# A change to a kernel

A Trainium2 kernel in raw Bass. Each change is traced through the code before it is run; then its result is given, and at the end why.

## The inputs

From the reference program:

~~~python
D_MODEL = 1024
BATCH = 1
SEQ = 2048
DEPTH = 1
DEC_BATCH = 8
DEC_SEQ = 16
PAST_LEN = 1024
CHUNK = 64
D_MIX = D_MODEL
D_A = D_MIX // 2
A_GROUPS = 4
A_GROUP_DIM = D_A // A_GROUPS
GMLP_CHUNK = 128
D_B = D_MIX - D_A
B_HEADS = 8
B_HEAD_DIM = D_B // B_HEADS
CONV_WIDTH = 4
LRU_C = 8.0
N_GROUPS = 4
EXPERTS_PER_GROUP = 8
N_EXPERTS = N_GROUPS * EXPERTS_PER_GROUP
TOP_K_INNER = 2
D_EXPERT = D_MODEL // 2
MOE_BLOCK = 128
EPS = 1e-6
kernel_name = "hymba_gmlp_rglru_hier_moe_stream_step"
~~~

The reference program's inputs, by name, type and shape:

~~~text
x_prompt: float32 [1, 2048, 1024]
x_sample: float32 [8, 16, 1024]
state_conv: float32 [1, 8, 3, 512]
state_rglru: float32 [1, 8, 512]
norm1_g: float32 [1, 1024]
w_in: float32 [1, 1024, 2048]
gmlp_ln_g: float32 [1, 512]
gmlp_ln_b: float32 [1, 512]
gmlp_w_s: float32 [1, 4, 128, 128]
gmlp_b_s: float32 [1, 4, 128]
conv_w: float32 [1, 4, 512]
conv_b: float32 [1, 512]
lru_w_a: float32 [1, 8, 64, 64]
lru_b_a: float32 [1, 8, 64]
lru_w_x: float32 [1, 8, 64, 64]
lru_b_x: float32 [1, 8, 64]
lru_lambda: float32 [1, 512]
w_out: float32 [1, 1024, 1024]
norm2_g: float32 [1, 1024]
router_group_w: float32 [1, 1024, 4]
router_group_b: float32 [1, 4]
router_expert_w: float32 [1, 1024, 32]
router_expert_b: float32 [1, 32]
expert_w_gate: float32 [1, 32, 1024, 512]
expert_w_up: float32 [1, 32, 1024, 512]
expert_w_down: float32 [1, 32, 512, 1024]
final_norm_g: float32 [1024]
~~~

## The kernel

This version passes the check below. Parts that the changes do not touch are left out, as marked.

~~~python
from contextlib import ExitStack
import concourse.bass as bass
from concourse import mybir
ALU = mybir.AluOpType
ACT = mybir.ActivationFunctionType
AX = mybir.AxisListType
F32 = mybir.dt.float32
U32 = mybir.dt.uint32
I32 = mybir.dt.int32
BF16 = mybir.dt.bfloat16
P = 128
D = 1024
KD = D // P
DA = 512
NC = DA // P
GT = 2
G = GT * P
SEQ = 2048
NPG = SEQ // G
STREAMS, FRAMES = 8, 16
NTOK = SEQ + STREAMS * FRAMES
NTILE = NTOK // P
TAPS = 4
NG, EPG = 4, 8
NE = NG * EPG
DE = 512
KE = DE // P
SIZES = (180, 156, 140, 132, 128)
CH = SIZES[0]
HF = CH // 2
# ... lines 31 to 33 left out
NW = NE + 1
# ... lines 35 to 39 left out
RG = 4
# ... lines 41 to 86 left out
def squares(g, what, t):
    if what == "in":
        if isinstance(g, int) and g == 0:
            return t
        return (g - 1) * 2 * GT + GT + t
    if isinstance(g, int) and g >= NPG - 1:
        return (NPG - 1) * 2 * GT + GT + 1 + (g - NPG + 1) * GT + t
    return g * 2 * GT + 2 * GT + t
def hymba_step(nc, a):
    with ExitStack() as ctx:
        def sb(name, shape, dt=F32):
            return ctx.enter_context(nc.sbuf_tensor(name, shape, dt))
        def sem(name):
            return ctx.enter_context(nc.semaphore(name))
# ... lines 101 to 109 left out
        rows_m = sb("rows_sb", [P, 2, GT, D])
        xa, xr = rows_m[:, 0], rows_m[:, 1]
        h2T = sb("h2T", [P, KD, P])
        cols_m = sb("cols_sb", [P, 2, KD, G])
        hT, catT = cols_m[:, 0], cols_m[:, 1]
        h2 = catT.rearrange("p k n -> p (k n)").rearrange("p (t d) -> p t d", t=GT)
# ... lines 116 to 125 left out
        g1b = sb("g1b", [P, D])
        g2b = sb("g2b", [P, D])
        lngb = sb("lngb", [P, DA])
        lnbb = sb("lnbb", [P, DA])
        bsb = sb("bsb", [P, NC, P])
        wsT = sb("wsT", [P, NC, P])
        wsTs = sb("wsTs", [P, NC, P])
# ... lines 133 to 138 stand in the diff
        ones = sb("ones", [P, len(SIZES) * NW])
        cw = sb("cw", [P, NC, TAPS])
        cb = sb("cb", [P, NC])
# ... lines 142 to 150 left out
        rstd = sb("rstd", [P, RG])
# ... lines 152 to 154 left out
        gl = sb("gl", [P, GT, 8])
        el = sb("el", [P, GT, NE])
# ... lines 157 to 160 left out
        mk = sb("mk", [P, GT, NG])
        ein = sb("ein", [P, GT, EPG])
        hot = sb("hot", [P, GT, 2, NE])
        picked = sb("picked", [P, GT, NE], BF16)
# ... lines 165 to 169 left out
        rk = sb("rk", [P, NE])
# ... lines 171 to 177 left out
        nch = sb("nch", [P, len(SIZES), NW])
        cend = sb("cend", [P, len(SIZES), NW])
        n = len(SIZES) * NW
        by_size = gS[:].rearrange("p a b -> p (a b)")[:, 0:5 * n].rearrange("p (x k e) -> p x k e", x=5, e=NW)
# ... lines 182 to 190 stand in the diff
        idx_y = sb("idx_y", [HF, 2, 2], U32)
        idx_a = sb("idx_a", [HF, 2, 1], U32)
        tok2 = sb("tok2", [HF, 2, 2])
        offy = sb("offy", [HF, 2, 1])
        far = sb("far", [HF, 2, 1])
        o = KD * DE
        wg_e = [x.rearrange("p (k f) -> p k f", k=KD) for x in (w_in[:, 0:o], w_in[:, 3 * o:4 * o])]
        wu_e = [x.rearrange("p (k f) -> p k f", k=KD)
# ... lines 199 to 204 left out
        yfin = [gate_f[0:HF, 2 * DW:2 * DW + D], xcT[0:HF].rearrange("p a b -> p (a b)")]
        o = 0
        xTm = w_out[:, o:o + KD * CH].rearrange("p (k h n) -> p k h n", k=KD, h=2)
        o += KD * CH
# ... lines 209 to 212 left out
        yT = w_out[:, o:o + KD * CH].rearrange("p (k n) -> p k n", k=KD)
        o += KD * CH
        ysb = w_out[0:HF, o:o + 2 * DW].rearrange("p (h d) -> p h d", h=2)
        o += 2 * DW
        junk = w_out[0:HF, o:o + D]
        g1row = vn[0:1].rearrange("p t d -> p (t d)")
        none_yet = aT.rearrange("p a b -> p (a b)")[:, 2 * CH:2 * CH + NTILE * (DW - D)]
# ... lines 220 to 224 left out
        g1_loaded = sem("g1_loaded")
        g1row_loaded = sem("g1row_loaded")
        xb_loaded = sem("xb_loaded")
# ... lines 228 to 233 stand in the diff
        const_dma = sem("const_dma")
        const_dve = sem("const_dve")
        const_pool = sem("const_pool")
# ... lines 237 to 241 left out
        sq_ready = sem("sq_ready")
# ... lines 243 to 260 left out
        h2_ready = [sem(f"h2_ready{t}") for t in range(GT)]
# ... lines 262 to 275 left out
        plan_ready = sem("plan_ready")
        w_loaded = [[sem(f"w_loaded{i}{x}") for x in ("gu", "d")] for i in range(2)]
        ix_loaded = sem("ix_loaded")
        xg_loaded = sem("xg_loaded")
        sg_ready = sem("sg_ready")
        nx_loaded = sem("nx_loaded")
# ... lines 282 to 303 left out
        def wait_full(eng, seg, it, job):
            eng.wait_ge(psum_full[JOBS.bank(seg, job)], JOBS.before(seg, it, job) + 1)
            return ps[JOBS.bank(seg, job)]
# ... lines 307 to 309 left out
        def wait_out(eng, seg, it, job):
            eng.wait_ge(psum_read[JOBS.bank(seg, job)], JOBS.before(seg, it, job) + 1)
        def full(seg, job):
            return psum_full[JOBS.bank(seg, job)]
        def read(seg, job):
            return psum_read[JOBS.bank(seg, job)]
# ... lines 316 to 327 left out
        def _(sp):
# ... lines 329 to 343 left out
            for dst, src in early:
                sp.dma_start(dst, src).then_inc(conv_loaded, 16)
# ... lines 346 to 353 left out
            sp.dma_start(g1b[:], a["norm1_g"].broadcast_to([P, D])).then_inc(g1_loaded, 16)
# ... lines 355 to 363 left out
            for dst, src in small:
                sp.dma_start(dst, src).then_inc(const_dma, 16)
# ... lines 366 to 373 left out
            wait_full(sp, "start", 0, "xT3")
# ... lines 375 to 378 left out
            for q in range(4):
                sp.dma_start(tv[q], tinit[0:NE * CPE // 4].rearrange("p n t -> p (n t)")).then_inc(table_ready, 16)
# ... lines 381 to 383 left out
            sp.dma_start(acc.rearrange("(n p) d -> p n d", p=P)[:, :, D:],
                         none_yet.rearrange("p (n d) -> p n d", d=DW - D)).then_inc(table_ready, 16)
            def quarter(i, j):
                return a["w_out"].rearrange("(k p) n -> p k n", p=P)[:, 4 * i:4 * i + 4, j * BANK:(j + 1) * BANK]
            def load_q(s, src):
                sp.dma_start(w_q[s], src).then_inc(wo_loaded[s], 16)
# ... lines 390 to 403 left out
            def rows(dst, g, t):
                n = g * GT + t
                return dst[0:NTOK].rearrange("(n p) d -> n p d", p=P)[bass.ds(n, 1)].rearrange("a p d -> p (a d)")
            def group(seg, it, g, nxt, tiles):
                for t in range(nxt):
                    if t == 0:
                        wait_full(sp, seg, it, "xT3")
                    load_x(g + 2, t, xa, xa_loaded)
                def store_x1(t, job):
                    wait_out(sp, seg, it, job)
                    sp.dma_start(rows(acc, g, t)[:, 0:D], xr[:, t]).then_inc(acc_stored[t], 16)
# ... lines 415 to 436 left out
                for t in range(tiles):
                    sp.wait_ge(h2_ready[t], g + 1)
                    sp.dma_start(rows(h2_rows, g, t), h2[:, t]).then_inc(h2_stored[t], 16)
            def next_xr(seg, it, g, tiles):
                for t in range(tiles):
                    sp.wait_ge(h2_stored[t], 16 * g)
# ... lines 443 to 448 stand in the diff
                group("loop", g - 1, g, GT, GT)
            next_xr("loop", NPG - 3, NPG - 2, GT)
            group("loop", NPG - 3, NPG - 2, 1, GT)
# ... lines 452 to 457 left out
            next_xr("last", 0, NPG, 1)
            sp.wait_ge(vn_ready, GT * NPG + 1)
            sp.dma_start(a["v_s"], vn[:, 0]).then_inc(state_out, 16)
            wait_out(sp, "last", 0, "xb1")
# ... lines 462 to 465 left out
            wait_full(sp, "last", 0, "u1")
            def gate_up(e, i):
                for dst, src in ((wg_e[i], a["w_gate"]), (wu_e[i], a["w_up"])):
                    sp.dma_start(dst, src.rearrange("e (k p) f -> e p k f", p=P)[bass.ds(e, 1)]
# ... lines 470 to 477 left out
            sp.dma_start(g1b[:], a["final_g"].broadcast_to([P, D])).then_inc(fg_loaded, 16)
            sp.wait_ge(acc_stored[0], 16 * (NPG + 1))
            sp.wait_ge(h2_stored[0], 16 * (NPG + 1))
            wait_out(sp, "plan", 0, "plan")
            chunks = sp.value_load(plan[0:1, 2 * P + len(SIZES) - 1:2 * P + len(SIZES)], min_val=2 * len(SIZES), max_val=P - 2)
# ... lines 483 to 487 left out
            with sp.Fori(2, chunks, 2) as q:
                for i in range(2):
                    e = expert(q + i)
                    wait_full(sp, "chunk", q + i - 2, f"gu{KE - 1}")
                    gate_up(e, i)
                    wait_full(sp, "chunk", q + i - 2, f"y{KD // 2 - 1}")
# ... lines 494 to 500 left out
        def _(pool):
# ... lines 502 to 504 left out
            nc.gpsimd.memset(ident[:], 0.0).then_inc(pool_link, 1)
# ... lines 506 to 525 left out
            def root(col, n):
                pool.wait_ge(sq_ready, n + 1)
# ... lines 528 to 574 left out
            with pool.Fori(1, NPG - 1) as g:
# ... lines 576 to 582 left out
            def gather():
                for h in range(2):
                    pool.indirect_dma_start(xg[:, h, :], None, h2_rows,
                                            bass.IndirectOffsetOnAxis(ap=idx_in[:, h, 0:1], axis=0),
                                            bounds_check=NTOK - 1, oob_is_err=False).then_inc(xg_loaded, 16)
            load_index_at(0, idx_in, ix_loaded)
            load_index_at(0, idx_nx, nx_loaded)
            for t in range(GT):
                pool.wait_ge(h2_stored[t], 16 * (NPG + (t == 0)))
                pool.wait_ge(acc_stored[t], 16 * (NPG + (t == 0)))
            wait_full(pool, "last", 0, "o01")
            pool.wait_ge(ix_loaded, 16)
# ... lines 595 to 600 stand in the diff
            def carried(n):
                pool.wait_ge(moe_carry, n)
                carry(pool).then_inc(moe_carry, 1)
            pool.wait_ge(xg_loaded, 32)
            load_index(1, idx_in, ix_loaded)
            pool.wait_ge(ix_loaded, 32)
            wait_full(pool, "pre", 0, "xT3")
            gather()
            for h in range(2):
                pool.dma_start(idx_y[:, h, :], table[0:CH].rearrange("(p h) c -> p h c", h=2)[:, h, :]).then_inc(y_stored, 16)
            load_index_at(NE * SLOTS, idx_out, none_loaded)
# ... lines 612 to 618 left out
            def roots(n):
                pool.wait_ge(ysq_ready, 2 * n + 3)
                carried(7 * n + 3)
                nc.gpsimd.tensor_scalar(rstd[0:HF, 0:2], ssq[0:HF, 0:2], 1.0 / D, EPS, ALU.mult,
                                        ALU.add).then_inc(yms_ready, 1)
                pool.wait_ge(yms_ready, n + 1)
                nc.gpsimd.tensor_tensor(rstd[0:HF, 0:2], rstd[0:HF, 0:2], mhalf[0:HF, 0:2], ALU.pow).then_inc(yrs_ready, 1)
# ... lines 626 to 635 left out
                pool.wait_ge(tok_link, n + 1)
                nc.gpsimd.tensor_tensor(tok2[:, :, 1:2], tok2[:, :, 0:1], far[:], ALU.add).then_inc(tok_ready, 1)
            pool.wait_ge(marks_ready, 3)
# ... lines 639 to 645 stand in the diff
                    carried(7 * q + 1 + h)
# ... lines 647 to 654 stand in the diff
                carried(7 * q + 4)
                nc.gpsimd.tensor_copy(idx_out[:], idx_nx[:]).then_inc(io_ready, 1)
                pool.wait_ge(io_ready, q + 1)
# ... lines 658 to 675 stand in the diff
        def _(pe):
            def inputs(seg, it, tiles, have):
                n = tiles * P
                pe.wait_ge(xn_ready, have)
                for j in range(4):
                    bank = wait_free(pe, seg, it, f"xT{j}")
                    for kk in range(2):
                        for t in range(tiles):
                            mm = pe.transpose(bank[:, kk * n + t * P:kk * n + (t + 1) * P],
                                              xa[:, t, (2 * j + kk) * P:(2 * j + kk + 1) * P], ident[:])
                    mm.then_inc(full(seg, f"xT{j}"), 1)
            def group(seg, it, g, tiles, prev, ahead):
                n = tiles * P
                def channels(kind, lo, p):
                    bank = wait_free(pe, seg, it, f"{kind}{p}")
                    for cc in range(2):
                        col = lo + (2 * p + cc) * P
                        for k in range(KD):
                            mm = pe.matmul(bank[:, cc * n:(cc + 1) * n], w_in_v[:, k, col:col + P], hT[:, k, 0:n],
                                           start=(k == 0), stop=(k == KD - 1))
                    mm.then_inc(full(seg, f"{kind}{p}"), 1)
# ... lines 697 to 710 left out
                for t in range(tiles):
# ... lines 712 to 714 left out
                    for k in range(KD):
                        mm = pe.matmul(bank[:, :], hT[:, k, t * P:(t + 1) * P], w_in_v[:, k, DA:2 * DA],
                                       start=(k == 0), stop=(k == KD - 1))
                    mm.then_inc(full(seg, f"v{t}"), 1)
# ... lines 719 to 721 left out
                for c in range(NC):
                    bank = wait_free(pe, seg, it, f"ga{c}")
                    pe.wait_ge(xc_ready, NC * g + c + 1)
                    for m in range(2):
                        mm = pe.matmul(bank[:, m * n:(m + 1) * n], wgate[:, m, c, :], xcT[:, c, 0:n], start=True, stop=True)
                    mm.then_inc(full(seg, f"ga{c}"), 1)
# ... lines 728 to 733 left out
                for t in range(tiles):
# ... lines 735 to 737 left out
                    for c in range(NC):
                        mm = pe.matmul(bank[:, c * P:(c + 1) * P], vn[:, t, c * P:(c + 1) * P], ws[:, c, :],
                                       start=True, stop=True)
                    mm.then_inc(full(seg, f"s{t}"), 1)
# ... lines 742 to 748 left out
                else:
                    where, counts = (((3, 2), (1, 0)), (1, 1, 1, 1)) if seg == "first" else \
                        (((2, 3), (0, 1)), (2 * NPG + 1, 2 * NPG - 1, 2 * NPG + 1, 2))
                    wait_out(pe, seg, it, "u1")
                    for x, count in enumerate(counts):
                        pe.wait_ge(wo_loaded[x], 16 * count)
                    for t in range(tiles):
                        for i in range(2):
                            if i:
                                pe.wait_ge(cat_ready, g + 1)
                            for h in range(2):
                                bank = wait_free(pe, seg, it, f"o{t}{h}")
                                for k in range(4):
                                    mm = pe.matmul(bank[:, :], catT[:, 4 * i + k, t * P:(t + 1) * P],
                                                   w_q[where[i][h]][:, k, :], start=(i == 0 and k == 0),
                                                   stop=(i == 1 and k == 3))
                                if i:
                                    mm.then_inc(full(seg, f"o{t}{h}"), 1)
                if ahead:
                    wait_out(pe, seg, it, "xT3")
            def products(seg, it, g):
                def product(job, lhs, s):
                    bank = wait_free(pe, seg, it, job)
                    for k in range(4):
                        mm = pe.matmul(bank[:, :], lhs[:, k, :], w_q[s][:, k, :], start=(k == 0), stop=(k == 3))
                    mm.then_inc(full(seg, job), 1)
# ... lines 775 to 780 left out
                wait_out(pe, seg, it, "u1")
# ... lines 782 to 789 left out
                pe.wait_ge(sum_ready, 4 * g)
                pe.wait_ge(wo_loaded[1], 32 * g + 16)
                product("p3", a2[:, :, 0:P], 1)
# ... lines 793 to 808 stand in the diff
            def count_places(seg, it, tiles, gp):
                bank = wait_free(pe, seg, it, "pf")
                n = tiles * NE
                pe.wait_ge(hot_ready, gp * GT + tiles)
                pe.matmul(bank[:, 0:n], before[:], picked[:, 0:tiles, :], start=True, stop=True)
                mm = pe.matmul(bank[:, n:2 * n], each[:], picked[:, 0:tiles, :], start=True, stop=True)
                mm.then_inc(full(seg, "pf"), 1)
# ... lines 816 to 823 left out
            wait_out(pe, "start", 0, "xT3")
            group("first", 0, 0, GT, 0, GT)
            pe.wait_ge(const_dve, 3)
            with pe.Fori(1, NPG - 1) as g:
                group("loop", g - 1, g, GT, GT, GT)
            group("final", 0, NPG - 1, GT, GT, 1)
            group("last", 0, NPG, 1, GT, 0)
            turn("tail", 0, 0, NPG)
            logits("tail", 0, 0)
            count_places("tail", 0, 1, NPG)
            bank = wait_free(pe, "plan", 0, "plan")
            pe.wait_ge(diag_ready, 1)
            for i in range(2):
                mm = pe.matmul(bank[:, i * P:(i + 1) * P], ones[:, 0:P], diag[:, i, :], start=True, stop=True)
            mm.then_inc(full("plan", "plan"), 1)
            def columns(seg, q, n, size):
                pe.wait_ge(xg_loaded, 32 * n + 32)
                for j in PAIRS:
                    bank = wait_free(pe, seg, q, f"xT{j}")
                    for k in range(2):
                        for h in range(2):
                            at, n = k * CH + h * HF, max(size // 2, TMIN)
                            mm = pe.transpose(bank[:, at:at + n], xg[0:n, h, (2 * j + k) * P:(2 * j + k + 1) * P],
                                              ident[0:n, 0:n])
                    mm.then_inc(full(seg, f"xT{j}"), 1)
            columns("pre", 0, 0, CH)
            wait_out(pe, "plan", 0, "plan")
            ends = size_ends(pe)
            wait_out(pe, "pre", 0, "xT3")
            def chunk(q, i, size):
                pe.wait_ge(w_loaded[i][0], 16 * (q - i) + 32)
                for f in range(KE):
                    bank = wait_free(pe, "chunk", q, f"gu{f}")
                    for m, w in enumerate((wg_e[i], wu_e[i])):
                        for k in range(KD):
                            mm = pe.matmul(bank[:, m * CH:m * CH + size], w[:, k, f * P:(f + 1) * P],
                                           xTm[:, k, :, 0:size // 2],
                                           start=(k == 0), stop=(k == KD - 1))
                    mm.then_inc(full("chunk", f"gu{f}"), 1)
                columns("chunk", q, q + 1, size)
                wait_out(pe, "chunk", q, f"gu{KE - 1}")
                pe.wait_ge(w_loaded[i][1], 8 * (q - i) + 16)
                for j in PAIRS:
                    bank = wait_free(pe, "chunk", q, f"y{j}")
                    for k in range(2):
                        d = (2 * j + k) * P
                        for f in range(KE):
                            mm = pe.matmul(bank[:, k * CH:k * CH + size], wd_e[i][:, f, d:d + P], hTm[:, f, 0:size],
                                           start=(f == 0), stop=(f == KE - 1))
                    mm.then_inc(full("chunk", f"y{j}"), 1)
                for i in range(2):
                    wait_out(pe, "chunk", q, f"y{1 + 2 * i}")
                    for h in range(2):
                        bank = wait_free(pe, "chunk", q, f"r{i}{h}")
                        for d in range(4):
                            at, n = h * (size // 2), max(size // 2, TMIN)
                            mm = pe.transpose(bank[0:n, d * P:(d + 1) * P], yT[:, 4 * i + d, at:at + n], ident[:])
                        mm.then_inc(full("chunk", f"r{i}{h}"), 1)
                wait_out(pe, "chunk", q, "xT3")
            for k, size in enumerate(SIZES):
                with pe.Fori(ends[k], ends[k + 1], 2) as q:
                    for i in range(2):
                        chunk(q + i, i, size)
# ... lines 887 to 893 stand in the diff
                        .then_inc(read(seg, f"h2T{t}{half}"), 1)
# ... lines 895 to 903 stand in the diff
                for j in range(4):
                    bank = wait_full(act, seg, it, f"xT{j}")
                    nc.scalar.copy(hT[:, 2 * j:2 * j + 2, 0:n], bank[:, 0:2 * n].rearrange("p (k n) -> p k n", k=2))\
                        .then_inc(read(seg, f"xT{j}"), 1)
            def group(seg, it, g, tiles, prev, ahead):
                n = tiles * P
                act.wait_ge(halo_ready, g + 1)
                for p in range(2):
                    if 0 < p <= prev:
                        h2_columns(seg, it, p - 1, g - 1, squares(g - 1, "x1", prev - 1) + 1)
                    bank = wait_full(act, seg, it, f"xb{p}")
                    if seg == "last":
# ... lines 916 to 921 left out
                    ins.then_inc(read(seg, f"xb{p}"), 1)
                if prev > 1:
                    h2_columns(seg, it, 1, g - 1, squares(g - 1, "x1", prev - 1) + 1)
                for c in range(NC):
# ... lines 926 to 929 left out
                    ins.then_inc(read(seg, f"ga{c}"), 1)
                for t in range(prev):
                    router_exp(t, g - 1)
                for t in range(ahead):
                    act.wait_ge(xa_loaded[t], 16 * g + 32)
                    square(xa[:, t], t, squares(g + 1, "in", t))
# ... lines 936 to 943 left out
                for p in range(2):
# ... lines 945 to 947 left out
                    nc.scalar.activation(gt[:, 2 * p:2 * p + 2, 0:n], v, ACT.Square)\
                        .then_inc(read(seg, f"gg{p}"), 1)
                act.wait_ge(gin_ready, g + 1)
                nc.scalar.activation(gt[:, :, 0:n], gt[:, :, 0:n], ACT.Tanh, scale=GELU_C).then_inc(gth_ready, 1)
                act.wait_ge(q_ready, g + 1)
# ... lines 953 to 958 stand in the diff
            for t in range(GT):
                act.wait_ge(xa_loaded[t], 16)
                square(xa[:, t], t, squares(0, "in", t))
# ... lines 962 to 970 left out
            group("first", 0, 0, GT, 0, GT)
            with act.Fori(1, NPG - 1) as g:
# ... lines 973 to 979 stand in the diff
                    bank = wait_full(act, seg, q, f"xT{j}")
                    both = bank[:, 0:2 * CH].rearrange("p (x n) -> p x n", n=HF)[:, :, 0:size // 2]
                    nc.scalar.copy(xTm[:, 2 * j:2 * j + 2].rearrange("p k h n -> p (k h) n")[:, :, 0:size // 2], both)\
                        .then_inc(read(seg, f"xT{j}"), 1)
            def row_squares(n):
                for h in range(2):
# ... lines 986 to 988 left out
                    nc.scalar.activation(junk, ysb[:, h, 0:D], ACT.Square, accum_out=ssq[0:HF, h:h + 1]).then_inc(ysq_ready, 1)
            def chunk(q, size):
                for f in range(KE):
                    bank = wait_full(act, "chunk", q, f"gu{f}")
                    nc.scalar.activation(sg[:, f, 0:size], bank[:, 0:size], ACT.Silu).then_inc(sg_ready, 1)
                row_squares(q)
                x_columns("chunk", q, size)
                act.wait_ge(part_stored, 32 * q + 32)
                act.wait_ge(yfin_ready, 2 * q + 2)
                for i in range(2):
                    bank = wait_full(act, "chunk", q, f"r{i}0")
                    nc.scalar.copy(ysb[0:size // 2, 0, i * BANK:(i + 1) * BANK], bank[0:size // 2, :])\
                        .then_inc(read("chunk", f"r{i}0"), 1)
            act.nop().then_inc(ysq_ready, 1)
            x_columns("pre", 0, CH)
            wait_out(act, "plan", 0, "plan")
# ... lines 1005 to 1010 left out
        def _(dve):
# ... lines 1012 to 1024 left out
            start_p, plink, plan_n = linked(dve_plan)
            def input_rows(g, tiles):
                for t in range(tiles):
                    dve.wait_ge(rs_ready, squares(g, "in", t) + 1)
# ... lines 1029 to 1033 left out
            V.memset(gl[:], -3.0e38).then_inc(const_dve, 1)
# ... lines 1035 to 1038 left out
            for t in range(GT):
                dve.wait_ge(rs_ready, squares(0, "in", t) + 1)
                for h in range(2):
# ... lines 1042 to 1047 left out
                    else:
                        ins.then_inc(read("start", f"gb{h}"), 1)
# ... lines 1050 to 1057 left out
            def group(seg, it, g, tiles, prev, ahead):
                n = tiles * P
                start_m(g * MAIN)
                for c in range(NC):
                    if c % 2 == 0:
                        wait_out(dve, seg, it, f"xb{c // 2}")
                    if seg == "last":
                        src = [xbs[:, c, :, k:k + FRAMES] for k in range(TAPS)]
                        dst = xcT[:, c, 0:n].rearrange("p (s f) -> p s f", f=FRAMES)
                    else:
                        src = [xbT[:, c, k:k + n] for k in range(TAPS)]
# ... lines 1069 to 1082 left out
                for t in range(tiles):
# ... lines 1084 to 1095 left out
                    ins.then_inc(read(seg, f"v{t}"), 1)
# ... lines 1097 to 1115 left out
                for t in range(tiles):
# ... lines 1117 to 1126 left out
                    ins.then_inc(read(seg, f"s{t}"), 1)
# ... lines 1128 to 1130 left out
                def mixer_a():
                    for p in range(2):
                        bank = wait_full(dve, seg, it, f"u{p}")
                        V.tensor_tensor(catT[:, 2 * p:2 * p + 2, 0:n], bank[:, 0:2 * n].rearrange("p (c n) -> p c n", c=2),
                                        sS[:, 2 * p:2 * p + 2, 0:n], ALU.mult).then_inc(read(seg, f"u{p}"), 1)
# ... lines 1136 to 1162 left out
                if seg != "last":
                    mixer_a()
                if seg in ("loop", "final"):
                    a1, a2 = catT[:, 0:4], catT[:, 4:8]
                    wait_out(dve, seg, it, "u1")
# ... lines 1168 to 1172 left out
                if prev:
                    assign(seg, it, prev, g - 1)
                if seg in ("loop", "final"):
# ... lines 1176 to 1181 stand in the diff
                    bank = wait_full(dve, seg, it, job)
                    x = xr[:, t, h * BANK:(h + 1) * BANK]
                    return V.tensor_tensor(x, bank[:, :], x, ALU.add)
                if seg in ("loop", "final"):
                    both = sums[:, 0].rearrange("p k n -> p (k n)")
                    add("p2", 0, 0).then_inc(read(seg, "p2"), 1)
                    add("p4", 1, 0).then_inc(read(seg, "p4"), 1)
# ... lines 1189 to 1191 left out
                    add("p5", 0, 1).then_inc(read(seg, "p5"), 1)
                    V.tensor_copy(both, ps[JOBS.bank(seg, "p1")][:, :]).then_inc(read(seg, "p1"), 1)
                    wait_out(dve, seg, it, "p1")
                    bank = wait_full(dve, seg, it, "p6")
                    V.tensor_tensor(both, bank[:, :], both, ALU.add).then_inc(read(seg, "p6"), 1)
                    wait_out(dve, seg, it, "p6")
                    wait_out(dve, seg, it, "p5")
                    V.tensor_tensor(xr[:, 0, BANK:], xr[:, 0, BANK:], both, ALU.add).then_inc(both_ready, 1)
                    dve.wait_ge(both_ready, 2 * g - 1)
                    add("p3", 0, 1).then_inc(read(seg, "p3"), 1)
# ... lines 1202 to 1205 left out
                    V.tensor_tensor(xr[:, 1].rearrange("p (h n) -> p h n", h=2), xr[:, 1].rearrange("p (h n) -> p h n", h=2),
                                    sums[:, 0:1].rearrange("p s k n -> p s (k n)").broadcast_to([P, 2, BANK]),
                                    ALU.add).then_inc(read(seg, "p7"), 1)
                else:
                    for t in range(tiles):
                        for h in range(2):
                            add(f"o{t}{h}", t, h).then_inc(read(seg, f"o{t}{h}"), 1)
                for t in range(tiles):
                    dve.wait_ge(rs_ready, squares(g, "x1", t) + 1)
                    V.scalar_tensor_tensor(out=h2[:, t], in0=xr[:, t], scalar=rstd[:, GT + t:GT + t + 1], in1=g2b[:],
                                           op0=ALU.mult, op1=ALU.mult).then_inc(h2_ready[t], 1)
                if seg == "first":
                    assert main[1] == MAIN, main[1]
# ... lines 1219 to 1226 stand in the diff
                carry(dve)
                clink(V.max_index(i8[:, t, 0], m8[:, t, 0], gl[:, t]))
                clink(V.tensor_copy(rf[:, t, 0:1], i8[:, t, 0, 0:1]))
                clink(V.tensor_scalar(mk[:, t], iota32[:, 0:NG], rf[:, t, 0:1], None, ALU.is_equal))
                clink(V.tensor_scalar(ein[:, t], el[:, t, 0:EPG], mk[:, t, 0:1], None, ALU.mult))
                for j in range(1, NG):
                    clink(V.scalar_tensor_tensor(out=ein[:, t], in0=el[:, t, j * EPG:(j + 1) * EPG],
# ... lines 1234 to 1241 left out
                V.tensor_scalar(hot[:, t, 0], iota32[:, 0:NE], rf[:, t, 1:2], None, ALU.is_equal)
                clink(V.tensor_scalar(hot[:, t, 1], iota32[:, 0:NE], rf[:, t, 2:3], None, ALU.is_equal))
                V.tensor_tensor(picked[:, t], hot[:, t, 0], hot[:, t, 1], ALU.add).then_inc(hot_ready, 1)
                V.tensor_scalar(dv[:, t, 0:NG], gl[:, t, 0:NG], m8[:, t, 0, 0:1], None, ALU.subtract)
                V.tensor_tensor(dv[:, t, NG:NG + 1], m8[:, t, 1, 1:2], m8[:, t, 1, 0:1], ALU.subtract).then_inc(dv_ready, 1)
                assert choose_n[1] == CHOOSE, choose_n[1]
            def take_places(seg, it, tiles):
                bank = wait_full(dve, seg, it, "pf")
                V.tensor_copy(places[:, 0:64 * tiles], bank[:, 0:64 * tiles]).then_inc(read(seg, "pf"), 1)
            def assign(seg, it, tiles, gp):
                bank = places
                wait_out(dve, seg, it, "pf")
                for t in range(tiles):
                    start_a((gp * GT + t) * ASSIGN)
                    dve.wait_ge(pay_free, gp + 1)
                    dve.wait_ge(dve_exp, gp * GT + t + 1)
# ... lines 1258 to 1274 left out
                    dve.wait_ge(count_ready, gp * GT + t + 1)
# ... lines 1276 to 1286 left out
            last = len(SIZES) - 1
# ... lines 1288 to 1298 left out
            plink(V.tensor_tensor(nch[:, 0, 0:1], over[:, last, 0:1], whole[:, 0:1], ALU.add))
            plink(V.tensor_scalar(nch[:, 0, 0:1], nch[:, 0, 0:1], 1.0, None, ALU.max))
            plink(V.reduce_sum(pq[:, 4:4 + last], nch[:, 1:, 0:NE], AX.X))
            plink(V.tensor_scalar(nch[:, 1:, NE], pq[:, 4:4 + last], 0.0, None, ALU.is_equal))
            flat = lambda x: x.rearrange("p k e -> p (k e)")
            plink(V.tensor_tensor_scan(flat(cend[:]), ones[:, 0:len(SIZES) * NW], flat(nch[:]), 0.0, ALU.mult, ALU.add))
            V.tensor_copy(cslot[:, 0], ebase[:])
            for k in range(1, len(SIZES)):
                V.scalar_tensor_tensor(out=cslot[:, k], in0=whole[:], scalar=float(CH), in1=ebase[:],
                                       op0=ALU.mult, op1=ALU.add)
            plink(V.tensor_tensor(flat(cstart), flat(cend[:]), flat(nch[:]), ALU.subtract))
            plink(V.scalar_tensor_tensor(out=flat(cslot), in0=flat(cstart), scalar=-float(CH), in1=flat(cslot),
# ... lines 1311 to 1313 left out
            plink(V.tensor_scalar(flat(mine[:, 1]), flat(cend[:]), pcol[:, 0:1], None, ALU.is_le))
            V.tensor_scalar(flat(cslot), flat(cslot), pq[:, 2:3], None, ALU.add)
            plink(V.tensor_tensor(flat(mine[:, 0]), flat(mine[:, 0]), flat(mine[:, 1]), ALU.subtract))
            plink(V.tensor_tensor_reduce(flat(mine[:, 1]), flat(mine[:, 0]), flat(cslot), 1.0, 0.0, ALU.mult, ALU.add,
                                         pq[:, 1:2]))
            for k in range(len(SIZES)):
                ins = V.tensor_tensor(mine[:, 1, k], mine[:, 0, k], iota32[:], ALU.mult)
# ... lines 1321 to 1339 stand in the diff
            ends = size_ends(dve)
            def add_rows(n):
                dve.wait_ge(part_loaded, 32 * n + 32)
                dve.wait_ge(tok_ready, n + 1)
                V.scalar_tensor_tensor(out=idx_a[:], in0=part[:, :, D:D + 1], scalar=float(FAR), in1=tok2[:, :, 0:1],
                                       op0=ALU.mult, op1=ALU.add).then_inc(ia_ready, 1)
                V.scalar_tensor_tensor(out=offy[:], in0=part[:, :, D:D + 1], scalar=-float(FAR), in1=tok2[:, :, 1:2],
                                       op0=ALU.mult, op1=ALU.add).then_inc(oy_ready, 1)
                for h in range(2):
                    for i in range(2):
                        wait(dve, read("chunk", f"r{i}{h}"), JOBS.before("chunk", n, f"xT{2 * i + h}"))
                    V.scalar_tensor_tensor(out=ysb[:, h, 0:D], in0=ysb[:, h, 0:D],
                                           scalar=idx_out[:, h, 1:2].bitcast(F32), in1=part[:, h, 0:D], op0=ALU.mult, op1=ALU.add).then_inc(added, 1)
            def norm_rows(n):
# ... lines 1354 to 1357 left out
                for h in range(2):
                    V.scalar_tensor_tensor(out=yfin[h], in0=ysb[:, h, 0:D], scalar=rstd[0:HF, h:h + 1],
                                           in1=g1b[0:HF], op0=ALU.mult, op1=ALU.mult).then_inc(yfin_ready, 1)
            def chunk(q, size):
                for f in range(KE):
                    bank = ps[JOBS.bank("chunk", f"gu{f}")]
                    dve.wait_ge(sg_ready, KE * q + f + 1)
                    V.tensor_tensor(hTm[:, f, 0:size], bank[:, CH:CH + size], sg[:, f, 0:size], ALU.mult)\
                        .then_inc(read("chunk", f"gu{f}"), 1)
                    if f == 1:
                        add_rows(q)
                for j in PAIRS:
                    bank = wait_full(dve, "chunk", q, f"y{j}")
                    V.tensor_copy(yT[:, 2 * j:2 * j + 2, 0:size], pair(bank, size)).then_inc(read("chunk", f"y{j}"), 1)
# ... lines 1372 to 1375 left out
                for i in range(2):
                    bank = wait_full(dve, "chunk", q, f"r{i}1")
                    V.tensor_copy(ysb[0:size // 2, 1, i * BANK:(i + 1) * BANK], bank[0:size // 2, :])\
                        .then_inc(read("chunk", f"r{i}1"), 1)
            V.memset(ysb[:, :, D:], 1.0).then_inc(marks_ready, 1)
            V.memset(part[:, :, D:], 0.0).then_inc(marks_ready, 1)
# ... lines 1382 to 1388 left out
def kernel(**inputs):
# ... lines 1390 to 1419 left out
    rows = lambda v: np.moveaxis(v, (1, 0), (-2, -1)).reshape(*v.shape[2:], DA)
# ... lines 1421 to 1424 left out
~~~

## The check

Each version is built for the chip and then run in the instruction-level simulator with its race detector on. The run must end, and the outputs must be finite and agree with the reference within bounds. A version can fail by a data race, a semaphore race, a deadlock, NaN or inf, wrong values, a read of memory that it has not written, or a refusal by the build. The simulator fills memory that was never written with NaN and refuses most reads of bytes that still belong to an earlier tile.

## Change 1, to the kernel above

~~~diff
--- before.py
+++ after.py
@@ -133,6 +133,7 @@
         wgate = sb("wgate", [P, 2, NC, P])
         rw = sb("rw", [P, KD, NG + NE])
         rb = sb("rb", [P, NG + NE])
+        g2c = sb("g2c", [P, KD, 1])
         ident = sb("ident", [P, P])
         before = sb("before", [P, P], BF16)
         each = sb("each", [P, P], BF16)
@@ -182,9 +183,9 @@
         over = by_size[:, 4]
         cstart, cslot, mine = by_size[:, 0], by_size[:, 1], by_size[:, 2:4]
         pq = sb("pq", [P, 8])
-        pairs = sb("pairs", [P, len(SIZES)])
+        pairs = sb("pairs", [P, len(SIZES) + 1])
         diag = sb("diag", [P, 2, P])
-        plan = sb("plan", [1, 2 * P + len(SIZES)], I32)
+        plan = sb("plan", [1, 2 * P + len(SIZES) + 1], I32)
         idx_in = sb("idx_in", [HF, 2, 2], U32)
         idx_out = sb("idx_out", [HF, 2, 2], U32)
         idx_nx = sb("idx_nx", [HF, 2, 2], U32)
@@ -228,6 +229,8 @@
         mix_ready = sem("mix_ready")
         wo_loaded = [sem(f"wo_loaded{i}") for i in range(4)]
         sum_ready = sem("sum_ready")
+        g2c_loaded = sem("g2c_loaded")
+        rwg_ready = sem("rwg_ready")
         both_ready = sem("both_ready")
         wsTs_loaded = sem("wsTs_loaded")
         conv_loaded = sem("conv_loaded")
@@ -443,6 +446,7 @@
                     sp.wait_ge(acc_stored[t], 16 * g)
                     load_x(g, t, xr, xr_loaded)
             group("first", 0, 0, GT, GT)
+            sp.dma_start(g2c[:], a["norm2_g"].rearrange("a (k p) -> p k a", p=P), allow_slow_non_contiguous=True).then_inc(g2c_loaded, 16)
             keep_mixed()
             with sp.Fori(1, NPG - 2) as g:
                 next_xr("loop", g - 1, g, GT)
@@ -595,6 +599,7 @@
             gather()
             wait_out(pool, "plan", 0, "plan")
             chunks = pool.value_load(plan[0:1, 2 * P + len(SIZES) - 1:2 * P + len(SIZES)], min_val=2 * len(SIZES), max_val=P - 2)
+            final_q = pool.value_load(plan[0:1, 2 * P + len(SIZES):2 * P + len(SIZES) + 1], min_val=2 * len(SIZES) - 1, max_val=P - 3)
             def load_index(q, dst, s):
                 row = pool.value_load(plan[0:1, bass.ds(q + P, 1)], min_val=0, max_val=NE * SLOTS)
                 load_index_at(row, dst, s)
@@ -639,7 +644,7 @@
             pool.wait_ge(none_loaded, 16)
             fetch_rows()
             row_numbers(0)
-            with pool.Fori(0, chunks) as q:
+            def finish(q, more):
                 pool.wait_ge(ia_ready, q + 1)
                 for h in range(2):
                     pool.wait_ge(added, 2 * q + 1 + h)
@@ -647,8 +652,9 @@
                     pool.indirect_dma_start(acc, bass.IndirectOffsetOnAxis(ap=idx_a[:, h, 0:1], axis=0),
                                             ysb[:, h, :], None,
                                             bounds_check=NTOK - 1, oob_is_err=False).then_inc(part_stored, 16)
-                pool.wait_ge(xg_loaded, 32 * q + 64)
-                load_index(q + 2, idx_in, ix_loaded)
+                if more:
+                    pool.wait_ge(xg_loaded, 32 * q + 64)
+                    load_index(q + 2, idx_in, ix_loaded)
                 roots(q)
                 pool.wait_ge(nx_loaded, 16 * q + 16)
                 pool.wait_ge(part_stored, 32 * q + 32)
@@ -658,18 +664,23 @@
                 carried(7 * q + 5)
                 fetch_rows()
                 row_numbers(q + 1)
-                pool.wait_ge(ix_loaded, 16 * q + 48)
-                wait_full(pool, "chunk", q, "xT3")
+                if more:
+                    pool.wait_ge(ix_loaded, 16 * q + 48)
+                    wait_full(pool, "chunk", q, "xT3")
                 carried(7 * q + 6)
-                gather()
-                load_index(q + 1, idx_nx, nx_loaded)
+                if more:
+                    gather()
+                    load_index(q + 1, idx_nx, nx_loaded)
                 store_rows(q, 7 * q + 7)
+            with pool.Fori(0, final_q) as q:
+                finish(q, True)
+            finish(final_q, False)
             carried(7 * chunks + 1)
             carried(7 * chunks + 2)
             roots(chunks)
             store_rows(chunks, 7 * chunks + 4)
-            pool.wait_ge(xg_loaded, 32 * chunks + 64)
-            pool.wait_ge(nx_loaded, 16 * chunks + 16)
+            pool.wait_ge(xg_loaded, 32 * chunks + 32)
+            pool.wait_ge(nx_loaded, 16 * chunks)
             pool.wait_ge(part_stored, 32 * chunks)
             pool.wait_ge(y_stored, 32 * chunks + 64)
         @block.tensor
@@ -793,16 +804,23 @@
                 pe.wait_ge(wo_loaded[2], 32 * g + 32)
                 product("p7", a1[:, :, P:], 2)
             def turn(seg, it, t, gp):
-                pe.wait_ge(h2_ready[t], gp + 1)
+                tail = seg == "tail"
+                if not tail:
+                    pe.wait_ge(h2_ready[t], gp + 1)
                 for i, half in enumerate("ab"):
                     bank = wait_free(pe, seg, it, f"h2T{t}{half}")
+                    if tail:
+                        wait_out(pe, "last", 0, f"o0{i}")
+                    rows = xr if tail else h2
                     for k in range(4):
                         kk = 4 * i + k
-                        mm = pe.transpose(bank[:, k * P:(k + 1) * P], h2[:, t, kk * P:(kk + 1) * P], ident[:])
+                        mm = pe.transpose(bank[:, k * P:(k + 1) * P], rows[:, t, kk * P:(kk + 1) * P], ident[:])
                     mm.then_inc(full(seg, f"h2T{t}{half}"), 1)
             def logits(seg, it, t):
                 bank = wait_free(pe, seg, it, f"lg{t}")
                 wait_out(pe, seg, it, f"h2T{t}b")
+                if seg == "tail":
+                    pe.wait_ge(rwg_ready, 1)
                 for k in range(KD):
                     mm = pe.matmul(bank[:, 0:NG + NE], h2T[:, k, :], rw[:, k, :], start=(k == 0), stop=(k == KD - 1))
                 mm.then_inc(full(seg, f"lg{t}"), 1)
@@ -887,7 +905,8 @@
         @block.scalar
         def _(act):
             def h2_columns(seg, it, t, gp, sq_n):
-                act.wait_ge(sq_ready, sq_n)
+                if seg != "tail":
+                    act.wait_ge(sq_ready, sq_n)
                 for i, half in enumerate("ab"):
                     bank = wait_full(act, seg, it, f"h2T{t}{half}")
                     nc.scalar.copy(h2T[:, 4 * i:4 * i + 4, :], bank[:, :].rearrange("p (k n) -> p k n", k=4))\
@@ -895,9 +914,9 @@
             def router_exp(t, gp):
                 act.wait_ge(dv_ready, gp * GT + t + 1)
                 nc.scalar.activation(dv[:, t, 0:NG + 1], dv[:, t, 0:NG + 1], ACT.Exp).then_inc(dve_exp, 1)
-            def square(src, col, n):
+            def square(src, col, n, junk=h2T[:].rearrange("p a b -> p (a b)")):
                 wait(act, sq_ready, n)
-                nc.scalar.activation(h2T[:].rearrange("p a b -> p (a b)"), src, ACT.Square,
+                nc.scalar.activation(junk, src, ACT.Square,
                                      accum_out=ssq[:, col:col + 1]).then_inc(sq_ready, 1)
             def input_columns(seg, it, tiles):
                 n = tiles * P
@@ -953,6 +972,8 @@
                 nc.scalar.activation(qT[:, :, 0:n], qT[:, :, 0:n], ACT.Sqrt, scale=-1.0).then_inc(gain_ready, 1)
                 if ahead:
                     input_columns(seg, it, ahead)
+                if seg == "last":
+                    return
                 for t in range(tiles):
                     wait_out(act, seg, it, ("p3", "p7")[t] if seg in ("loop", "final") else f"o{t}1")
                     square(xr[:, t], GT + t, squares(g, "x1", t))
@@ -973,7 +994,11 @@
                 group("loop", g - 1, g, GT, GT, GT)
             group("final", 0, NPG - 1, GT, GT, 1)
             group("last", 0, NPG, 1, GT, 0)
-            h2_columns("tail", 0, 0, NPG, squares(NPG, "x1", 0) + 1)
+            act.wait_ge(sq_ready, squares(NPG, "x1", 0))
+            h2_columns("tail", 0, 0, NPG, 0)
+            wait_out(act, "last", 0, "o01")
+            wait_full(act, "last", 0, "u1")
+            square(xr[:, 0], GT, squares(NPG, "x1", 0), hT.rearrange("p k n -> p (k n)")[:, 0:D])
             router_exp(0, NPG)
             def x_columns(seg, q, size):
                 for j in PAIRS:
@@ -1176,6 +1201,11 @@
                     dve.wait_ge(sum_ready, 4 * g - 1)
                     wait_full(dve, seg, it, "p2")
                     V.tensor_tensor(a2[:, :, 0:P], a2[:, :, 0:P], sums[:, 1], ALU.subtract).then_inc(sum_ready, 1)
+                if seg == "last":
+                    dve.wait_ge(g2c_loaded, 16)
+                    wait_full(dve, seg, it, "lg1")
+                    V.tensor_tensor(rw[:], rw[:], g2c[:].broadcast_to([P, KD, NG + NE]),
+                                    ALU.mult).then_inc(rwg_ready, 1)
                 for t in range(tiles):
                     dve.wait_ge(xr_loaded[t], 16 * g + 16)
                 def add(job, t, h):
@@ -1219,8 +1249,14 @@
             def choose(seg, it, t, gp):
                 start_c((gp * GT + t) * CHOOSE)
                 bank = wait_full(dve, seg, it, f"lg{t}")
-                V.tensor_tensor(gl[:, t, 0:NG], bank[:, 0:NG], rb[:, 0:NG], ALU.add)
-                V.tensor_tensor(el[:, t], bank[:, NG:NG + NE], rb[:, NG:], ALU.add).then_inc(read(seg, f"lg{t}"), 1)
+                if seg == "tail":
+                    V.scalar_tensor_tensor(out=gl[:, t, 0:NG], in0=bank[:, 0:NG], scalar=rstd[:, GT:GT + 1],
+                                           in1=rb[:, 0:NG], op0=ALU.mult, op1=ALU.add)
+                    V.scalar_tensor_tensor(out=el[:, t], in0=bank[:, NG:NG + NE], scalar=rstd[:, GT:GT + 1],
+                                           in1=rb[:, NG:], op0=ALU.mult, op1=ALU.add).then_inc(read(seg, f"lg{t}"), 1)
+                else:
+                    V.tensor_tensor(gl[:, t, 0:NG], bank[:, 0:NG], rb[:, 0:NG], ALU.add)
+                    V.tensor_tensor(el[:, t], bank[:, NG:NG + NE], rb[:, NG:], ALU.add).then_inc(read(seg, f"lg{t}"), 1)
                 wait_out(dve, seg, it, f"lg{t}")
                 carry(dve)
                 clink(V.max(m8[:, t, 0], gl[:, t]))
@@ -1321,19 +1357,20 @@
             plink(ins)
             plink(V.reduce_sum(pq[:, 0:1], flat(mine[:, 1]), AX.X))
             plink(V.tensor_scalar(pq[:, 0:1], pq[:, 0:1], float(NE - 1), None, ALU.min))
-            plink(V.tensor_scalar(pairs[:], cend[:, :, NE], 0.5, 0.25, ALU.mult, ALU.add))
+            plink(V.tensor_scalar(pairs[:, 0:len(SIZES)], cend[:, :, NE], 0.5, 0.25, ALU.mult, ALU.add))
             plink(V.tensor_scalar(pairs[:], pairs[:], 1.5 * 2 ** 23, None, ALU.add))
             plink(V.tensor_scalar(pairs[:], pairs[:], -1.5 * 2 ** 23, 2.0, ALU.add, ALU.mult))
             for k in range(1, len(SIZES)):
                 plink(V.scalar_tensor_tensor(out=pairs[:, k:k + 1], in0=pairs[:, k - 1:k], scalar=2.0,
                                              in1=pairs[:, k:k + 1], op0=ALU.add, op1=ALU.max))
+            V.tensor_scalar(pairs[:, last + 1:], pairs[:, last:last + 1], -1.0, None, ALU.add)
             plink(V.reduce_sum(pq[:, 3:4], flat(mine[:, 0]), AX.X))
             plink(V.tensor_scalar(pq[:, 3:4], pq[:, 3:4], -float(NE * SLOTS), float(NE * SLOTS), ALU.mult, ALU.add))
             plink(V.tensor_tensor(pq[:, 1:2], pq[:, 1:2], pq[:, 3:4], ALU.add))
             V.tensor_scalar(diag[:, 0], ident[:], pq[:, 0:1], None, ALU.mult)
             V.tensor_scalar(diag[:, 1], ident[:], pq[:, 1:2], None, ALU.mult).then_inc(diag_ready, 1)
             bank = wait_full(dve, "plan", 0, "plan")
-            V.tensor_copy(plan[0:1, 2 * P:2 * P + len(SIZES)], pairs[0:1]).then_inc(plan_ready, 1)
+            V.tensor_copy(plan[0:1, 2 * P:2 * P + len(SIZES) + 1], pairs[0:1]).then_inc(plan_ready, 1)
             dve.wait_ge(plan_ready, 1)
             V.tensor_copy(plan[0:1, 0:2 * P], bank[0:1, 0:2 * P]).then_inc(read("plan", "plan"), 1)
             wait_out(dve, "plan", 0, "plan")
~~~

### Trace

1. The hunks, in order.
- New SBUF tensor `g2c` [P, KD, 1].
- `pairs` grows from 5 to 6 columns; `plan` from 2·128+5 = 261 to 262 words.
- New semaphores `g2c_loaded`, `rwg_ready`.
- SP: DMA of `norm2_g` into `g2c`, +16 on `g2c_loaded`.
- Pool: `final_q` loaded from `plan` word 261.
- Pool: the loop body becomes `finish(q, more)`; the loop runs to `final_q`; the last trip drops `load_index` and `gather`; the closing waits on `xg_loaded` and `nx_loaded` are lowered.
- PE `turn`: for "tail" it transposes `xr` instead of `h2` and waits on the reads of `o00`, `o01` instead of `h2_ready`.
- PE `logits`: "tail" waits on `rwg_ready`.
- ACT: `h2_columns` skips `sq_ready` for "tail"; `square` takes a `junk` target; group "last" returns early; the last square moves behind `h2_columns` and writes `hT`.
- DVE group "last": `rw` scaled in place by `g2c`.
- DVE `choose`: "tail" scales the logits by `rstd[:, GT]`.
- DVE plan: the first op writes `pairs[:, 0:5]`, a new op writes `pairs[:, 5:]`, the copy into `plan` takes six words.

2. `g2c`. The source view `"a (k p) -> p k a"` gives [128, 8, 1], one 4-byte run per element, 1024 descriptors in all. The Trainium skill, DMA: Bandwidth & Descriptors, puts the limit at 65,535 descriptors per engine for the SP queue, far above this. DVE reads `g2c` after `dve.wait_ge(g2c_loaded, 16)`, the full count of the only DMA on that semaphore. SBUF grows by 32 bytes for `g2c` and 4 bytes each for `pairs` and `plan`.

3. Does the scaling of `rw` overtake an earlier reader? In group "last", `prev` is GT = 2, so the logits of group 7 for both tiles are computed in segment "last". `wait_full(dve, seg, it, "lg1")` waits for the increment on the last matmul of `lg1`. The Trainium skill, TensorE: Matmul & The Clock Gate, states that matmuls complete in program order, so `lg0` is done as well if it is issued first; that call order lies in left-out lines. The later reader, `logits("tail")`, waits on `rwg_ready` ≥ 1, raised by the scaling itself. The operands `rw` and broadcast `g2c` both start at partition 0, fp32, SBUF, which VectorE accepts.

4. Tail `turn`. `xr[:, 0]` is last written by `add("o00", 0, 0)` and `add("o01", 0, 1)`, each incrementing `read("last", "o0h")`. Half i transposes columns 512·i to 512·i+511 and waits on `o0{i}`, the write of exactly those columns. The other accesses to `xr` at that time (`store_x1`, the ACT square, the DVE `h2` op) only read. The dropped `h2_ready[0]` wait guarded `h2`, which this transpose no longer touches. The arithmetic holds: (x·rstd·g2)·rw equals rstd·(x·(g2·rw)), with row k·128+p of `rw` scaled by `g2c[p, k]`.

5. ACT tail. `squares(8, "x1", 0)` = 7·4 + 2 + 1 + 1·2 + 0 = 33. ACT waits for `sq_ready` ≥ 33, so squares 0 to 32, which used `h2T` as junk, have finished before the copies into `h2T`. The earlier PE readers of `h2T` (`lg1` of "last") precede the tail transposes on PE, and `wait_full` on `h2T0a` covers them. Square 33 now writes `hT[:, 0:1024]` after `wait_full(act, "last", 0, "u1")`; the printed readers of `hT` are the `channels` and `v` matmuls, and whether `u1` is the last of them is decided in left-out lines. Is there a cycle? Square 33 needs the `h2T0a/b` banks full, which need the DVE adds of `o00`, `o01`; these come before DVE's `rs_ready` ≥ 34 wait. The chain runs forward with no loop.

6. Tail `choose`. `rstd[:, 2:3]` is written by Pool's `root` for square 33. DVE waited on `rs_ready` ≥ `squares(8, "x1", 0) + 1` = 34 in group "last", earlier on its own queue, so the value is there. Each op has one PSUM tensor input, `rb` and the scalar in SBUF at partition 0. Both are legal.

7. Pool counts, with `chunks` = C and `final_q` = C − 1. `xg_loaded`: two gathers before the loop give 64, trips 0 to C−2 add 32 each, total 32C + 32. For C = 10 that is 352. PE's last `columns("chunk", 9, 10, …)` waits for 32·10 + 32 = 352, met by trip 8. The closing wait is 352 too. `nx_loaded`: 16 + 16·(C−1) = 16C; trip q waits 16q + 16, so trip 0 waits 16, trip 5 waits 96, trip 9 waits 160 = 16C. `ix_loaded`: trip q raises it to 16q + 48 and waits for that; the last trip does neither. `carried` calls stay in every trip. The dropped `wait_full(pool, "chunk", q, "xT3")` guarded only the overwrite of `xg`, which is gone with it. The counts agree.

8. Who writes `pairs[:, 5]` before its first read? In the passing code `pairs` had five columns and the first op wrote all of them. Now:
- `V.tensor_scalar(pairs[:, 0:len(SIZES)], cend[:, :, NE], 0.5, 0.25, …)` writes columns 0 to 4.
- `V.tensor_scalar(pairs[:], pairs[:], 1.5 * 2 ** 23, None, ALU.add)` is unchanged and reads columns 0 to 5.
- The next op reads all six again.
- `V.tensor_scalar(pairs[:, last + 1:], pairs[:, last:last + 1], -1.0, …)` writes column 5, with `last` = 4, only after the k loop.
`pairs` is its own `sb` tensor, and column 5 is new in this change. Every use of the name that the diff touches is printed, and none writes column 5 earlier. All these ops sit in order on the DVE queue, so the second op reads 128 unwritten words on every schedule. Filled with NaN, they stay NaN through both ops; the k loop touches columns 0 to 4 only, and the new op then overwrites column 5 with C − 1. The NaN does not reach `plan`, but an unwritten read and a non-finite intermediate both occur.

9. Neighbours of the new op on DVE. It reads column 4 after the `plink` of k = 4, and the definition of `linked` is left out. It carries no increment of its own; three `plink` ops follow on the same engine before the copy into `plan`, and whether those links order it depends on the same left-out definition. Pool reads word 261 after `wait_out(pool, "plan", 0, "plan")`, which follows `plan_ready`. With C between 10 and 126, C − 1 lies in 9 to 125, matching `min_val` and `max_val`.

10. Weighing. The read of unwritten `pairs[:, 5]` in step 8 is certain on every schedule. The possible faults rank below it: the junk write into `hT` (step 5) and the order of `lg0` and `lg1` (step 3) come earlier in time but are closed by printed waits as far as the lines show, and a register shortage from `final_q` is not indicated by any printed line. The forecast is a stop at the second `pairs` op for reading memory never written; a report as NaN on the way is the next likeliest form, and a pass would need the simulator to tolerate both.

Verdict before the run: it reads memory that it has not written, or goes out of bounds (chance of passing: 17 in 100).

### Result

The version read memory that it had not written, or went out of bounds.

~~~text
RuntimeError: Attempt to read data for sbuf tensor pairs (id: 73) accessed memory that's partially uninitialized
~~~

## Trying a fix

Step 8 found this fault: the tensor `pairs` in the message is partially uninitialized because column 5 is unwritten when `pairs[:]` is read by the second op. The rounding op after it reads the same column, so both need the slice `0:len(SIZES)`.

~~~diff
--- before.py
+++ after.py
@@ -1359,6 +1359,6 @@
             plink(V.tensor_scalar(pq[:, 0:1], pq[:, 0:1], float(NE - 1), None, ALU.min))
             plink(V.tensor_scalar(pairs[:, 0:len(SIZES)], cend[:, :, NE], 0.5, 0.25, ALU.mult, ALU.add))
-            plink(V.tensor_scalar(pairs[:], pairs[:], 1.5 * 2 ** 23, None, ALU.add))
-            plink(V.tensor_scalar(pairs[:], pairs[:], -1.5 * 2 ** 23, 2.0, ALU.add, ALU.mult))
+            plink(V.tensor_scalar(pairs[:, 0:len(SIZES)], pairs[:, 0:len(SIZES)], 1.5 * 2 ** 23, None, ALU.add))
+            plink(V.tensor_scalar(pairs[:, 0:len(SIZES)], pairs[:, 0:len(SIZES)], -1.5 * 2 ** 23, 2.0, ALU.add, ALU.mult))
             for k in range(1, len(SIZES)):
                 plink(V.scalar_tensor_tensor(out=pairs[:, k:k + 1], in0=pairs[:, k - 1:k], scalar=2.0,
~~~

Both rounding ops then touch only the five written columns, and column 5 is first written from column 4 after the k loop, before the six-word copy reads it. The number of `plink` calls and the space stay the same. The remaining risk is a fault that this stop hid: the new column-5 op has no increment of its own, and the shortened Pool loop, with its extra register, had not yet run. The unlinked form stands at other passing places, so a pass is likelier. Chance of passing: 77 in 100.

The patched version passed the check.

The pass confirms that slicing both rounding ops removes the refused read, and that the checker raises nothing against the rest of the change, the Pool loop to `final_q` included; the patched version was not run on a chip. The patch cures the fault that the check reports, a read of unwritten words whose values never reach `plan`; it changes no value that the program uses, and gives up no overlap and no part of the change. The two slices were tested only together. The other place would be a write of column 5 ahead of both ops.

## Why change 1 failed

The rule comes from the message: every byte that an input operand of a VectorE op like this one covers must have been written before the op reads it, even where a later op overwrites the result. Before the change the same two whole-tensor ops were safe, since `pairs` had five columns and the first op wrote all of them.

By the code only the checker objects: both ops are elementwise, and column 5 is overwritten before the copy. A chip run of either version: not run.

The trace in hindsight. Step 8 decided it, by listing the writers of column 5 of `pairs` in queue order. The result settles the doubt of step 10: the simulator stops at the unwritten read rather than reporting NaN. The doubts of steps 3, 5 and 9 (order of `lg0` and `lg1`, the junk write into `hT`, the unlinked op before the copy into `plan`) rested on left-out lines; the patched version keeps those lines and the race detector accepted them, which settles the check and nothing about the chip. Step 6 assumed that `root` raises `rs_ready`, and step 7 assumed 16 per index load; both lie in left-out lines.

To carry over. When a change adds a column to an SBUF tensor, go through every op whose input covers that column, those that name the whole tensor with `[:]` included, and check that the column is written before the first of them reads it.
